# A change to a kernel

A Trainium2 kernel in raw Bass. Each change is traced through the code before it is run; then its result is given, and at the end why.

## The inputs

From the reference program:

~~~python
D_MODEL = 2048
BATCH = 1
SEQ = 512
DEPTH = 1
MEM_LEN = 256
MIX_W = D_MODEL
LRU_W = MIX_W // 4
LRU_BLOCKS = 4
LRU_CONV = 4
LRU_C = 8.0
ML_W = 3 * MIX_W // 8
ML_HEADS = 4
ML_DH = ML_W // ML_HEADS
ML_QKV_BLOCK = 4
ML_CONV = 4
ML_CHUNK = 128
MO_W = MIX_W - LRU_W - ML_W
MO_HEADS = 6
MO_DH = MO_W // MO_HEADS
MOBA_BLOCK = 256
MOBA_TOPK = 3
MOBA_Q_CHUNK = 16
XA_HEADS = 4
XA_DH = 128
XA_W = XA_HEADS * XA_DH
RMS_EPS = 1e-6
LN_EPS = 1e-5
NEG_INF = -1e30
SPLIT_SIZES = (LRU_W, LRU_W, ML_W, ML_W, ML_W, ML_HEADS, ML_HEADS, MO_W, MO_W, MO_W, MO_W)
IN_COLS = sum(SPLIT_SIZES)
SPLIT_POINTS = tuple(int(v) for v in np.cumsum(SPLIT_SIZES)[:-1])
N_MEM = 256
EPS = 1e-6
NEG = -1e30
POOL_WINDOWS = (2, 4, 8, 16)
POOL_GROUPS = 4
POOL_GW = D_MODEL // 8
POOL_W = POOL_GROUPS * POOL_GW
SWA_CONFIGS = ((128, 1), (512, 4), (2048, 16))
SWA_GROUPS = 3
SWA_HPG = 4
SWA_HEADS = SWA_GROUPS * SWA_HPG
HEAD_DIM = 128
SWA_QKV = SWA_HEADS * HEAD_DIM
BLK = 128
GLA_HEADS = 4
def setup_inputs(seed=0):
    out = dict(first_inputs(seed))
    for name, value in second_inputs(seed + 1).items():
        if name != "x":
            out[name + "_2"] = value
    return out
def setup_inputs(seed=0):
    import zlib
    import numpy as np
    out = dict(_drawn_inputs(seed))
    spreads = {}
    factors = {'lru_ba': 8.0,
     'lru_bx': 8.0,
     'ml_conv_b': 3.846,
     'ml_bi': 8.0,
     'ml_norm_g': 5.972,
     'xa_norm_g': 8.0,
     'mem_norm_g': 8.0,
     'g_mem_2': 8.0,
     'pool_scale_2': 21.849,
     'w_alpha_2': 4.757,
     'b_alpha_2': 8.0,
     'g_gla_2': 8.0,
     'w_br_swa_2': 3.183}
    for name, (base, spread) in spreads.items():
        noise = np.random.default_rng([zlib.crc32(name.encode()), seed]).standard_normal(out[name].shape)
        drawn = base * np.exp(spread * noise) if base else spread * noise
        out[name] = jnp.asarray(drawn.astype(out[name].dtype))
    for name, factor in factors.items():
        out[name] = (out[name] * factor).astype(out[name].dtype)
    return out
~~~

## The kernel

This version passes the check below. Parts that the changes do not touch are left out, as marked.

~~~python
from contextlib import ExitStack
import concourse.bass as bass
from concourse import mybir
ALU = mybir.AluOpType
ACT = mybir.ActivationFunctionType
AX = mybir.AxisListType.X
F32 = mybir.dt.float32
F32R = mybir.dt.float32r
U32 = mybir.dt.uint32
P = 128
T = 512
NT = T // P
D = 2048
# ... lines 14 to 70 left out
class Events:
    def __init__(self, sem, names):
        self.sem, self.names = sem, names.split()
# ... lines 74 to 78 left out
        self.eng, self.sem, self.base, self.n = eng, sem, 0, 0
# ... lines 80 to 87 left out
        self.before = self.base + self.n
# ... lines 89 to 92 left out
def build(nc, a, out, stop=None):
    with ExitStack() as ctx:
        base = (nc.sbuf_base + 63) // 64 * 64
        place = [base]
        def take(size):
            at = place[0]
            place[0] += (size + 63) // 64 * 64
            return at
        def at(name, shape, offset, dt=F32):
            return nc.alloc_sbuf_tensor_at(name, shape, dt, offset=offset)
        def keep(name, shape, dt=F32):
# ... lines 104 to 106 left out
            return at(name, shape, take(n), dt)
        class Region:
            def __init__(self, *stretches):
                self.stretches = [list(s) for s in stretches]
            def __call__(self, name, shape, dt=F32):
# ... lines 112 to 115 left out
                for s in self.stretches:
                    if s[0] + n <= s[1]:
                        s[0] += n
                        return at(name, shape, s[0] - n, dt)
# ... lines 120 to 123 left out
        ht_hi = at("ht_hi", [P, KT, T], ht_hi_at, F32R)
        ht_lo = at("ht_lo", [P, KT, T], ht_lo_at, F32R)
# ... lines 126 to 129 left out
        xy = at("xy", [P, KT, T], xy_at)
        kv1_at = take(8192)
        k1, v1 = at("k1", [P, 4, M], kv1_at), at("v1", [P, 4, 2, P], kv1_at + 4096)
        kv2_at = take(8192)
        k2, v2 = at("k2", [P, 4, M], kv2_at), at("v2", [P, 4, 2, P], kv2_at + 4096)
# ... lines 135 to 148 left out
            return ctx.enter_context(nc.psum_tensor(name, [P, 512], F32))
        proj = [psum("proj0"), psum("proj1")]
        S = [psum(f"s{i}") for i in range(4)]
        TB = [psum("t0"), psum("t1")]
        def sem(name):
            return ctx.enter_context(nc.semaphore(name))
        raw_ready = [sem(f"raw_ready{i}") for i in range(RING)]
        mem_half_ready = sem("mem_half_ready")
        hi_done, lo_done, half_done = sem("hi_done"), sem("lo_done"), sem("half_done")
        part_done = sem("part_done")
        bank_free = [sem("bank_free0"), sem("bank_free1")]
        ht_ready, yh_ready = sem("ht_ready"), sem("yh_ready")
        dve_chain, act_chain = sem("dve_chain"), sem("act_chain")
        dve_phase, act_phase = sem("dve_phase"), sem("act_phase")
        norms_in, params_in, consts_built = sem("norms_in"), sem("params_in"), sem("consts_built")
        mem_in = [[sem(f"mem{x}_in{c}") for c in range(4)] for x in range(2)]
        x_in, weights_in = [sem(f"x_in{t}") for t in range(NT)], sem("weights_in")
        spilled, out_done = sem("spilled"), sem("out_done")
        tile_in = [sem("tile_in0"), sem("tile_in1")]
        def events(name, names):
            return Events(sem(name), names)
        x_spill = nc.dram_tensor("x_spill", (KT, P, T), F32, kind="Internal").ap()
        x3_spill = nc.dram_tensor("x3_spill", (T, D), F32, kind="Internal").ap()
        def wait(eng, ev, name, task=0):
            eng.wait_ge(ev.sem, ev.value(name, task))
        pro = Region((m_at, m_end))
        mem_tok = pro("mem_tok", [P, 4, D])
        x_t = at("x_t", [P, KT, T], m_at)
        stack = [pro(f"stack{i}", [P, P]) for i in range(3)]
        lru_wa, lru_wx = pro("lru_wa", [P, 4, P]), pro("lru_wx", [P, 4, P])
        x_tok = at("x_tok", [P, NT, D], xy_at)
        r_in = small[:, 32:40]
        r_mem, r_x = pro("r_mem", [P, T]), pro("r_x", [P, T])
        mlg_raw, mlg_w = pro("mlg_raw", [P, KT, 8]), pro("mlg_w", [P, KT * 16 + 112], F32R)
        unread = at("unread", [P, D], kv1_at)
        r_diag = at("r_diag", [P, 8, P], kv2_at)
        x_n = [at(f"x_n{i}", [P, T], kv2_at + 4096 + 2048 * i) for i in range(2)]
        lru = Region((m_at, m_at + 32768))
        l_xp = lru("l_xp", [P, 3 + T])
        l_w = lru("l_w", [P, 2, P])
        l_xc, l_tr, l_ti, l_t, l_rd, l_q, l_a, l_s, l_h, l_tz, l_sz = [
            lru(f"l_{n}", [P, T]) for n in "xc tr ti t rd q a s h tz sz".split()]
        ml = Region((m_at, m_at + 27648), (m_at + 32768, m_end))
        mb = Region((m_at + 27648, m_at + 32768))
        m_up, m_uc = ml("m_up", [P, 3 + T]), ml("m_uc", [P, T])
        m_q, m_k = ml("m_q", [P, 4, T]), ml("m_k", [P, 3, T])
        m_h = ml("m_h", [P, NT, 2, ML_DH])
        m_e = [at("m_e0", [P, 1280], xy_at + 10 * 2048), ml("m_e1", [P, 1280])]
        m_bd = mb("m_bd", [P, 3, 3, P])
        m_neg = mb("m_neg", [P, P])
        m_v = ml("m_v", [P, NT, 2, ML_DH + 1])
        m_sm = ml("m_sm", [P, 72])
        m_wd, m_bdmask = at("m_wd", [P, 3, 6, 4], xy_at + 7 * 2048), at("m_bdmask", [P, P], xy_at + 8 * 2048)
        mr = Region((xy_at + 10 * 2048, xy_at + 16 * 2048))
        r_ig, r_f, r_b, r_r = [mr(f"r_{n}", [P, T]) for n in "ig f b r".split()]
        m_g, m_gc = mr("m_g", [P, T]), mr("m_gc", [P, NT, P])
        m_vc = m_uc
        mo = Region((m_at, m_end))
        a_v, a_q, a_k, a_vt, a_z = [mo(f"a_{n}", [P, T]) for n in "v q k vt z".split()]
        a_l, a_pt = mo("a_l", [P, 1280]), mo("a_pt", [P, NT, T])
        a_st = mo("a_st", [P, 12])
        a_strip = mo("a_strip", [P, T])
        nrm = Region((m_at, m_end))
        n_acc, n_sq, n_x0, n_x1, n_rstd, n_t0, n_t1 = [
            nrm(f"n_{n}", [P, T]) for n in "acc sq x0 x1 rstd t0 t1".split()]
        b_q = nrm("b_q", [P, T])
        b_st = [nrm(f"b_st{i}", [P, 12]) for i in range(2)]
        b_l = [nrm("b_l0", [P, 1024]), at("b_l1", [P, 1024], m_at + 8192)]
        b_pt = nrm("b_pt", [P, 1024])
        o_at = m_at + 13 * 2048 + 64
        behind_x3 = Region((o_at, m_end))
        o_hi, o_lo = behind_x3("o_hi", [P, 4, T], F32R), behind_x3("o_lo", [P, 4, T], F32R)
        n_ss = behind_x3("n_ss", [P, 48])
# ... lines 222 to 228 stand in the diff
        g_kkt, g_at, g_mask = [gl(f"g_{n}", [P, NT, P]) for n in "kkt at mask".split()]
        g_keep = gl("g_keep", [P, T // 2])
        g_wh = gl("g_wh", [32, P])
        g_st = gl("g_st", [P, 7, GLA_DV])
        g_z = gl("g_z", [P, 2, T])
        g_o = at("g_o", [P, NT, GLA_DV], gl.stretches[2][0])
        g_kt, g_kk, g_x, g_b, g_e, g_y, g_qt = [gl(f"g_{n}", [P, T]) for n in "kt kk x b e y qt".split()]
        g_lr = gl("g_lr", [32, T])
        g_dec = [small[:, 20:28], small[:, 28:36]]
        g_sq, g_rs = small[:, 36:40], small[:, 44:48]
        mg = Region((m_at + 32768, m_end))
        e_th, e_tmp = [mg("e_th0", [P, T]), mg("e_th1", [P, T])], mg("e_tmp", [P, T])
        yh = at("yh", [P, 8, T], m_at, F32R)
        yl = at("yl", [P, 8, T], m_at + 16384, F32R)
        y_f = at("y_f", [P, 8, T], m_at + 16384)
        sw = Region((m_at + 8192, m_at + 16384), (m_at + 24576, m_end), (kv1_at, kv1_at + 8192))
        w_l, w_pt = sw("w_l", [P, 1920]), sw("w_pt", [P, 2, T])
        w_vt = sw("w_vt", [P, 3, T])
        w_fwd, w_bwd = sw("w_fwd", [P, P]), sw("w_bwd", [P, P])
        w_v, w_q, w_k, w_z = [sw(f"w_{n}", [P, T]) for n in "v q k z".split()]
        w_strip4, w_strip16 = sw("w_strip4", [P, P]), sw("w_strip16", [P, P])
        w_strip1 = sw("w_strip1", [P, M])
        w_st, w_sel, w_spread = sw("w_st", [P, 96]), sw("w_sel", [P, 64]), sw("w_spread", [P, 96])
        w_near, w_far, w_nat = w_st[:, 0:8], w_st[:, 8:24], w_st[:, 24:40]
        w_wt, w_den, w_a, w_ac = w_st[:, 40:52], w_st[:, 52:64], w_st[:, 64:76], w_st[:, 76:84]
        w_top, w_mod4, w_part8 = w_st[:, 84:88], w_st[:, 88:92], w_st[:, 92:96]
        po = Region((m_at + 32768, m_end), (kv1_at, kv1_at + 8192), (kv2_at, kv2_at + 8192))
        p_w = at("p_w", [P, 4, 2, 2, P], kv1_at)
        po.stretches.pop(1)
        p_u = [po(f"p_u{i}", [P, 16 + T]) for i in range(2)]
        p_s = [po(f"p_s{i}", [P, 16 + T]) for i in range(2)]
        p_p = [po(f"p_p{i}", [P, T]) for i in range(2)]
        p_z, p_rc = po("p_z", [P, T]), po("p_rc", [P, 4, 16])
        mm = Region((m_at + 32768, m_end), (kv1_at, kv1_at + 8192))
        c_q, c_z0, c_z1 = [mm(f"c_{n}", [P, T]) for n in "q z0 z1".split()]
        c_z = [c_z0, c_z1]
        c_st = mm("c_st", [P, 12])
        c_l = at("c_l", [P, 1024], kv1_at)
        c_pt = at("c_pt", [P, 2, T], kv1_at + 4096)
        x3t = at("x3t", [P, NT, D], m_at)
        g_row = at("g_row", [P, D], m_at + 32768)
        y_tok = at("y_tok", [P, NT, D], xy_at)
        y_ss, y_v, y_r = small[:, 20:36], small[:, 36:40], small[:, 44:48]
        r_x3, r_h2 = small[:, 40:44], small[:, 44:48]
        w1, w2 = a["w_in"][0], a["w_in_2"][0]
        x_r = small[:, 38:42]
        HT_X, HT_Y, HT_X1, HT_U, HT_H2, HT_MERGED = range(0, 6 * KT, KT)
        Z_X1 = 1
        YH_XA, YH_GLA, YH_SWA, YH_MEM, YH_POOL, YH_END = 0, 4, 12, 16, 20, 28
        A_MO, A_XA, A_MEM = 0, 6, 10
        def ready(n):
            return not isinstance(n, int) or n > 0
        def classes(t):
            return t.rearrange("p (i c b) -> p b c i", c=4, b=4)
        def need(eng, s, n):
            if ready(n):
                eng.wait_ge(s, n)
        att_s, att_l, att_e, att_p, att_c = [sem(f"att_{n}") for n in
                                             "scores logits exps probs_t probs_copied".split()]
        att_o, att_ok, att_y, att_vt, att_vc = [sem(f"att_{n}") for n in
                                                        "out out_kept y v_t v_copied".split()]
        att_k, att_rc, att_w = [sem(f"att_{n}") for n in "k sums_inverted weighted".split()]
        norm_sum, norm_root, norm_t, norm_hi = [sem(f"norm_{n}") for n in "sum root t hi".split()]
        norm_sq, norm_acc = sem("norm_sq"), sem("norm_acc")
        par_pe, par_dve = sem("par_pe"), sem("par_dve")
        mem_t = [sem("mem_t0"), sem("mem_t1")]
        mem_hi, mem_ready = sem("mem_hi"), [sem("mem_ready0"), sem("mem_ready1")]
        in_ss, in_root, in_rec, in_diag, r_rows, r_mem_kept = [sem(f"in_{n}") for n in "ss root rec diag rows mem_kept".split()]
        r_x_kept, k1_kept = sem("in_x_kept"), sem("k1_kept")
        xt_pe, xt_x = sem("xt_pe"), sem("xt_x")
        lru_pe, lru_act, lru_dve = events("lru_pe", "gates"), events("lru_act", "z i t root"), \
            events("lru_dve", "xc s y")
        mlg_in, mlg_hi, mlg_ready, mlg_done = [sem(f"mlg_{n}") for n in "in hi ready done".split()]
        mlg_pe, mlg_act, mlg_dve = events("mlg_pe", "gates g"), events("mlg_act", "ln rows gc"), \
            events("mlg_dve", "rows")
        ml_pe = events("ml_pe", "qk0 v0 qk1 v1 qk2 la0 lb0 v2 o0 la1 o1 sa0 sb0 sc0 lb1 num0 o2 sa1 sb1 sc1 num1 "
                       "y0 y1 y2")
        ml_act = events("ml_act", "th0 q0 th1 vt0 q1 th2 vt1 q2 o0 f0 d0 vt2 o1 f1 d1 o2 z0 z1 root z2")
        ml_dve = events("ml_dve", "uc0 k0 v0 uc1 k1 v1 uc2 k2 v2 ot0 ot1 ea0 eb0 ec0 h0 ot2 ea1 eb1 ec1 h1 hn y")
        gla_pe = events("gla_pe", "kk at kv o ot")
        gla_wh, gla_zp, gla_ln, gla_bc, gla_ex = [sem(f"gla_{n}") for n in "wh zp ln bc ex".split()]
        gla_act = events("gla_act", "z0 z1 sq root hi0 hi1")
        gla_kkt_done, gla_qt = sem("gla_kkt_done"), sem("gla_qt")
        gla_dve = events("gla_dve", "kt kk at st o")
        gla_yd = events("gla_yd", "y0 y1")
# ... lines 314 to 320 stand in the diff
        swa_act = events("swa_act", "e2 w z n0 n1 n2 n3 c0 c1 c2 c3")
        mem_act = events("mem_act", "z")
        moz_act = events("moz_act", "z")
        merge_th = [sem("merge_th0"), sem("merge_th1")]
        pool_pe, pool_act, pool_dve = events("pool_pe", "mix"), events("pool_act", "z0 hi0 z1 hi1"), \
            events("pool_dve", "p y0 y1")
        ml_gate, ml_conv, ml_var = events("ml_gate", "rows"), sem("ml_conv"), sem("ml_var")
        yh_f, yh_hi = [sem(n) for n in "yh_f yh_hi".split()]
        merged_done, lru_c, lru_lam = sem("merged_done"), sem("lru_c"), sem("lru_lam")
        n_x = [n_x0, n_x1]
        gate_rows, gate_sel = xy[:, 9, :], small[:, 40:48]
        m_hf = m_h[:].rearrange("p c h d -> p (c h d)")
        ML_AT = (0, 512, 1024, 896)
        def m_ew(hh, kt, t, n=1):
            at0 = ML_AT[kt] + (t - kt) * P
            return m_e[hh][:, at0:at0 + n * P]
        def m_out(hh, t):
            return S[2 * hh + t // 2][:, t % 2 * 256:t % 2 * 256 + ML_DH + 1]
        m_hr = m_h[:].rearrange("p c h d -> p c (h d)")
        m_mv = m_sm[:, 32:48].rearrange("p (k s) -> p k s", s=2)
        y2_pe, y2_act, y2_dve = sem("y2_pe"), sem("y2_act"), sem("y2_dve")
        fin_ss, fin_root, fin_rstd, fin_out = sem("fin_ss"), sem("fin_root"), sem("fin_rstd"), sem("fin_out")
        x3_in, x3_scaled, g_row_in = sem("x3_in"), sem("x3_scaled"), sem("g_row_in")
        NPAR_DMA = sum(len(x) for x in STACKS[1:]) + 2
        CONSTS = 7 + len(MO_SLOPES) + len(SWA_SLOPES)
        BANKS = [S, [proj[0], proj[1], TB[0], TB[1]]]
        VB = [[TB[0], TB[1], proj[0], proj[1]], S]
        MEM_V, MEM_K, X_BANK = [proj, S[0:2]], [TB, S[2:4]], [proj[0], proj[1], TB[0], TB[1]]
        OUT_PARTS = [(t, c, c + n) for t, n in enumerate((1024, 1024, 1024, T)) for c in range(0, D, n)]
        def th(b, j):
            return 4 * b + j + 1
        def gla_kv(c):
            bank = (S[1], S[2], S[3], TB[1])[2 * (c % 2) + c // 4]
            x = (c // 2) % 2
            return bank[:, x * GLA_DV:(x + 1) * GLA_DV]
        named = {"mix_norm_g": a["mix_norm_g"][0], "xa_norm_g": a["xa_norm_g"][0],
                 "mem_norm_g": a["mem_norm_g"][0], "final_norm_g": a["final_norm_g"],
                 "g_pre": a["g_pre_2"][0], "g_post": a["g_post_2"][0], "g_mem": a["g_mem_2"][0],
                 "lru_conv_w": a["lru_conv_w"][0].rearrange("j c -> (j c)"), "lru_conv_b": a["lru_conv_b"][0],
                 "lru_ba": a["lru_ba"][0], "lru_bx": a["lru_bx"][0], "lru_lambda": a["lru_lambda"][0],
                 "ml_conv_w": a["ml_conv_w"][0].rearrange("j c -> (j c)"), "ml_conv_b": a["ml_conv_b"][0],
                 "ml_norm_g": a["ml_norm_g"][0], "pool_scale": a["pool_scale_2"][0],
                 "b_alpha": a["b_alpha_2"][0], "g_gla": a["g_gla_2"][0],
                 "b_merge": a["b_merge_2"][0].rearrange("b c -> (b c)")}
        def stack_rows(eng, s, part=slice(None)):
            rows, r = [], 0
            for name, n in STACKS[s]:
                rows.append((name, r, n))
                r += n
            for name, r, n in rows[part]:
                eng.dma_start(stack[s][r:r + n, :], named[name].rearrange("(k p) -> k p", p=P)).then_inc(
                    params_in if s else norms_in, 16)
        block = ctx.enter_context(nc.Block())
        @block.sync
        def _(sp):
            def half(b, j, src, n=P, ks=8, off=0, s=None):
                slot = j % RING
                if s is None:
                    need(sp, lo_done, th(b, j) - RING)
                dst = raw[:, slot, :].rearrange("p (k n) -> p k n", n=P)[:, off:off + ks, 0:n]
                sp.dma_start(dst, src.rearrange("(k p) n -> p k n", p=P)).then_inc(
                    raw_ready[slot] if s is None else s, 16)
            def unit(b, j, w, c):
                half(b, j, w[0:1024, bass.ds(c, P)])
                half(b, j + 1, w[1024:2048, bass.ds(c, P)])
            def loop(name, count, per, body):
                with sp.Fori(1, count + 1) as i:
                    body(H4[name] + (i - 1) * (per // RING), i - 1)
            wkv = [a["xa_wkv"][0], a["w_mem_kv_2"][0]]
            def mem_rows(x, c):
                cc = slice(512 * c, 512 * c + 512)
                sp.dma_start(mem_tok[:, 2 * x:2 * x + 2, cc], a["mem_2" if x else "mem"][0][:, cc].rearrange(
                    "(t p) n -> p t n", p=P)).then_inc(mem_in[x][c], 16)
# ... lines 394 to 542 left out
        def _(pe):
# ... lines 544 to 938 left out
            def x2_rows(g):
                pe.wait_ge(bank_free[0], Q2["xwo"] + 2 * g + 2)
                pe.wait_ge(bank_free[1], Q2["xwo"] + 2 * g + 2)
                for t in range(NT):
                    if g:
                        pe.wait_ge(x3_kept, 4 * g - 3 + t)
# ... lines 945 to 972 left out
            for t in range(2):
                pe.wait_ge(x3_kept, 13 + t)
                v_rows(1, t, range(4))
            pe.wait_ge(x3_kept, 16)
# ... lines 977 to 1234 left out
        def _(act):
# ... lines 1236 to 1258 left out
            act.activation(unread[:, 0:1], ones[:, 0:1], ACT.Square)
# ... lines 1260 to 1267 left out
            def in_square(n):
# ... lines 1269 to 1277 left out
                act.activation(unread[:], src, ACT.Square, accum_out=r_in[:, n:n + 1]).then_inc(in_ss, 1)
# ... lines 1279 to 1323 left out
            def squares(src, dst, n, gain=1.0, added=None):
                need(act, norm_acc, n if added is None else added)
                act.activation(dst, src, ACT.Square, scale=gain).then_inc(norm_sq, 1)
# ... lines 1327 to 1491 left out
            def exps(n, st, l, geo, masked):
                offs = [sum(g[1] for g in geo[:t]) * P for t in range(NT)]
                for t, (b0, nb) in enumerate(geo):
                    act.wait_ge(att_l, n * 4 + t + 1)
                    lt = l[:, offs[t]:offs[t] + nb * P]
                    act.activation(lt, lt if masked else S[t][:, 0:nb * P], ACT.Exp, bias=st[:, t:t + 1],
                                   accum_out=st[:, 4 + t:5 + t]).then_inc(att_e, 1)
# ... lines 1499 to 1564 left out
                for k in ks:
                    act.activation(ht_hi[:, k, :], xy[:, k, :], ACT.Copy, scale=col("xa_norm_g", k)).then_inc(norm_hi, 1)
            i = KT // 2 - 1
            wout_iter(i + H4["wout"], i + Q2["wout"], i, False, us=(0,))
            ahead(i + H4["wout"], 2)
            unit_in(i + H4["wout"], 2)
            x1_highs(range(8))
            ahead(H4["xq"], 0, 1)
            act.wait_ge(bank_free[1], i + Q2["wout"] + 1)
            x1_highs(range(8, 12))
            squares(xy[:, KT - 1, :], n_sq[:], Z_X1 + KT - 1)
            x1_highs(range(12, KT))
            ahead(H4["xq"], 1, 1)
            nt = {"rstd": n_rstd, "t": [n_t0, n_t1]}
            def xa_query(h):
                unit_in(H4["xq"], 2 * h + 1)
                act.wait_ge(att_s, 4 * (A_XA + h))
                act.activation(b_q[:], proj[h % 2][:], ACT.Copy, scale=HEAD_SCALE).then_inc(bank_free[h % 2], 1)
            def xa_exps(h, ts=range(NT)):
                st = b_st[h % 2]
                for t in ts:
                    act.wait_ge(att_l, (A_XA + h) * 4 + 2 * (t // 2) + 2)
                    act.activation(b_l[h % 2][:, t * M:(t + 1) * M], S[XA_SCORES[h][t // 2]][:, t % 2 * M:t % 2 * M + M],
                                   ACT.Exp, bias=st[:, t:t + 1], scale=x_r[:, t:t + 1], accum_out=st[:, 4 + t:5 + t]
                                   ).then_inc(att_e, 1)
            def xa_copies(h, ts):
                for t in ts:
                    act.wait_ge(att_p, (A_XA + h) * 4 + t + 1)
                    act.activation(b_pt[:, t * M:(t + 1) * M], TB[t % 2][:, 0:M], ACT.Copy).then_inc(att_c, 1)
            def xa_high(h):
                act.wait_ge(att_o, A_XA + h + 1)
                act.activation(o_hi[:, h, :], S[XA_OUT[h]][:], ACT.Copy).then_inc(yh_hi, 1)
            def xa_weighted(h):
                weighted(A_XA + h, b_st[h % 2], b_l[h % 2], FULL)
            xa_query(0)
            ahead(H4["xq"], 2)
            act.wait_ge(norm_sum, 1)
            act.activation(x_r, TB[1][:, 0:16].rearrange("p (t c) -> p t c", c=4)[:, :, 0], ACT.Sqrt, scale=1.0 / D,
                           bias=eps_rms).then_inc(norm_root, 1)
            act.dma_start(gf_row[:], a["final_norm_g"].rearrange("(o d) -> o d", o=1).to_broadcast([P, D])).then_inc(gf_in, 16)
            xa_query(1)
            ahead(H4["xq"], 4)
            xa_exps(0)
            xa_weighted(0)
            xa_exps(1)
            xa_weighted(1)
            xa_copies(0, (0, 1))
            xa_query(2)
            xa_copies(0, (2, 3))
            xa_high(0)
            ahead(H4["xq"], 6)
            xa_exps(2)
            xa_weighted(2)
            xa_copies(1, (0, 1))
            xa_query(3)
            xa_copies(1, (2, 3))
            xa_exps(3, (0, 1))
            xa_high(1)
            xa_copies(2, (0, 1))
            xa_exps(3, (2, 3))
            xa_copies(2, (2, 3))
            xa_weighted(3)
            xa_copies(3, (0, 1))
            xa_high(2)
            xa_copies(3, (2, 3))
            xa_high(3)
            act.dma_start(lr_raw[:], w2[:, C_GLR:C_GLR + 16].rearrange("(k p) n -> p k n", p=P)).then_inc(lr_in, 16)
            def x2_square(g, t):
                act.wait_ge(x2_t, 4 * g + t + 1)
                need(act, x2_sq, 4 * g + t)
                act.activation(n_t0[:], S[t][:], ACT.Square, accum_out=n_ss[:, 4 * t + g:4 * t + g + 1]).then_inc(x2_sq, 1)
            def x3_square(g, t):
# ... lines 1637 to 1646 stand in the diff
                elif n == KT - 1:
                    ahead(H4["gv"], 0, 1)
                elif n == KT:
                    ahead(H4["gv"], 1, 1)
                g, s = (n - 5) // 4, (n - 5) % 4
                if n >= 5 and s < 2:
                    x2_square(g, 2 * s)
                    x2_square(g, 2 * s + 1)
                elif n >= 5:
                    x3_square(g, 2 * s - 4)
                    x3_square(g, 2 * s - 3)
                    if s == 2:
                        x3_store(g)
                if n < KT:
                    act.wait_ge(bank_free[n % 2], Q2["xwo"] + n // 2 + 1)
                    act.activation(ht_hi[:, n, :], xy[:, n, :], ACT.Copy, scale=col("g_pre", n)).then_inc(norm_hi, 1)
            for t in range(NT):
                x2_square(3, t)
            for t in range(NT):
                x3_square(3, t)
            x3_store(3)
            act.wait_ge(x2_ms, 1)
            act.activation(small[:, 40:48], small[:, 40:48], ACT.Sqrt).then_inc(x2_root, 1)
            act.wait_ge(lr_in, 16)
            act.activation(lr_w[:, 0:KT * 32].rearrange("p (k n) -> p k n", n=32)[:, :, 0:16], lr_raw[:], ACT.Copy
                           ).then_inc(lr_hi, 1)
# ... lines 1673 to 1678 stand in the diff
            def v_kept(blk):
                for t in range(2):
                    act.wait_ge(gv_done, 4 * blk + t + 1)
                    act.activation(g_vt[:, t, blk * T:blk * T + T], VB[blk][t][:], ACT.Copy, scale=r_h2[:, t:t + 1]
                                   ).then_inc(gv_act, 1)
            for k in range(KT):
                ahead(H4["gv"], k + 2, 1)
                if k == KT - 2:
                    v_kept(0)
# ... lines 1688 to 1694 stand in the diff
                    unit_in(b, j + 1)
                    need(act, bank_free[1], q)
                    act.activation(e_th[t % 2][:], proj[0][:], ACT.Tanh, scale=0.5,
                                   bias=par[:, bass.ds(n + PARAM["b_merge"] + branch * KT, 1)]
                                   ).then_inc(bank_free[0], 1)
                def four(i, last=False):
                    b = i * 3 + b0
                    for t in range(4):
                        if t < 3 or not last:
                            ahead(b, 2 + 3 * t, 3)
                            gate(b, 2 + 3 * t, i * 4 + q0 + t, i * 4 + (t + 1), t + 1)
                if "first" in parts:
                    gate(b0, 0, q0, 0, 0)
                if "rest" in parts:
                    with act.Fori(0, 3) as i:
                        four(i)
                    four(3, True)
                    ahead(b0 + 9, 11, 1)
            def gla_highs(i):
                for x in range(2):
                    wait(act, gla_yd, f"y{x}", i)
                    act.activation(yh[:, 2 * i + x, :], y_f[:, 2 * i + x, :], ACT.Copy).then_inc(gla_act.sem, 1)
            def gla_gate(i, x):
                unit_in(H4["gla"] + 2 * i, 5 + 2 * x)
                act.activation(g_z[:, x, :], proj[x][:], ACT.Tanh, scale=0.5).then_inc(gla_act.sem, 1)
            def gla_root(i):
                wait(act, gla_pe, "o", i)
                for p2 in range(4):
                    o = (S[0], TB[0])[p2 // 2][:, (p2 % 2) * 256:(p2 % 2) * 256 + 256]
                    ins = act.activation(y_f[:, 2 * i + 1, 0:256], o, ACT.Square, accum_out=g_sq[:, p2:p2 + 1])
                    if p2 < 3:
                        link(ins)
                ins.then_inc(gla_act.sem, 1)
                wait(act, gla_act, "sq", i)
                act.activation(g_rs, g_sq, ACT.Sqrt, scale=1.0 / GLA_DV, bias=eps_rms).then_inc(gla_act.sem, 1)
            def gla_kkt(i):
                wait(act, gla_pe, "kk", i)
                act.activation(g_kkt[:], TB[0][:].rearrange("p (c n) -> p c n", n=P), ACT.Copy).then_inc(gla_kkt_done, 1)
            def gla_logs(i):
                act.wait_ge(gla_zp, i + 1)
                link(act.activation(g_x[:], S[3][:], ACT.Identity, bias=col("b_alpha", i)))
                if i < GLA_HEADS - 1:
                    wh_load(i + 1)
                link(act.activation(g_e[:], g_x[:], ACT.Abs))
                link(act.activation(g_e[:], g_e[:], ACT.Exp, scale=-1.0))
                act.activation(g_e[:], g_e[:], ACT.Ln, bias=ones[:, 0:1]).then_inc(gla_ln, 1)
            def gla_exps(i):
                act.wait_ge(gla_bc, i + 1)
                link.inc(act.activation(g_e[:], g_b[:], ACT.Exp, scale=1.0 / 16))
                link.inc(act.activation(g_y[:], g_b[:], ACT.Exp, scale=-1.0 / 16))
                link.inc(act.activation(g_x[:], g_x[:], ACT.Exp, scale=1.0 / 16))
                act.activation(g_dec[i % 2], g_b[:].rearrange("p (c n) -> p c n", n=64)[:, :, 63], ACT.Exp,
                               scale=1.0 / 16).then_inc(gla_ex, 1)
            for i in range(GLA_HEADS):
                last = i == GLA_HEADS - 1
                b = H4["gla"] + 2 * i
                if i:
                    ahead(b, 0)
                    gla_gate(i - 1, 1)
                    unit_in(b, 1)
                    ahead(b, 2)
                    gla_root(i - 1)
                    unit_in(b, 3)
                    ahead(b, 4)
                    gla_highs(i - 1)
                else:
                    ahead(b, 2)
                    gla_logs(0)
                    gla_exps(0)
                    ahead(b, 4)
                if last:
                    gla_kkt(i)
                    gla_gate(i, 0)
# ... lines 1768 to 1787 left out
            def swa_exps(i, g):
                for t in range(NT):
# ... lines 1790 to 1798 left out
                    ins = act.activation(lt, lt, ACT.Exp, bias=top, accum_out=den)
# ... lines 1800 to 1937 left out
            act.dma_start(x3t[:], x3_spill.rearrange("(t p) d -> p t d", p=P)).then_inc(x3_in, 16)
            act.dma_start(g_row[:], a["g_post_2"][0:1, :].to_broadcast([P, D])).then_inc(g_row_in, 16)
            def y2_squares(fb, t):
# ... lines 1941 to 1947 left out
                act.activation(dist[:], BANKS[fb % 2][t][:], ACT.Square, accum_out=y_ss[:, 4 * t + fb:4 * t + fb + 1]
# ... lines 1949 to 1970 left out
        def _(dve):
# ... lines 1972 to 2313 left out
                    dve.wait_ge(norm_hi, ht0 + k + 1)
                    hi = ht_hi[:, k, :].bitcast(F32)
                    if scale is None:
                        ins = dve.tensor_tensor(ht_lo[:, k, :], x[:, k, :], hi, SUB)
                    else:
                        ins = dve.scalar_tensor_tensor(ht_lo[:, k, :], x[:, k, :], scale, hi, MUL, SUB)
                    ins.then_inc(ht_ready, 1)
            lows(xy, HT_Y, None, range(8))
            moba_gate(MO_HEADS - 1)
            lows(xy, HT_Y, None, range(8, KT - 1))
            moba_y(MO_HEADS - 1)
            lows(xy, HT_Y, None, range(KT - 1, KT))
            dve.wait_ge(ht_ready, HT_Y + KT)
            phase_end()
            dve.memset(n_acc[:], 0.0).then_inc(norm_acc, 1)
            def x1_tile(b, i, u):
                n = i * 2 + u
                unit_in(b, 2 * u + 1)
                dve.wait_ge(tile_in[u], i * 16 + 16)
                dve.tensor_tensor(xy[:, n, :], proj[u][:], n_x[u][:], ADD).then_inc(bank_free[u], 1)
            def x1_sum(n):
                dve.wait_ge(norm_sq, n + 1)
                dve.wait_ge(norm_acc, n + Z_X1)
                dve.tensor_tensor(n_acc[:], n_acc[:], n_sq[:], ADD).then_inc(norm_acc, 1)
            def x1_lows(ks):
                for k in ks:
                    dve.wait_ge(norm_hi, HT_X1 + k + 1)
                    dve.scalar_tensor_tensor(ht_lo[:, k, :], xy[:, k, :], col("xa_norm_g", k), ht_hi[:, k, :].bitcast(F32),
                                             MUL, SUB).then_inc(ht_ready, 1)
            with dve.Fori(0, KT // 2 - 1) as i:
                for u in range(2):
                    x1_tile(i + H4["wout"], i, u)
                    x1_sum(i * 2 + u)
            i = KT // 2 - 1
            x1_tile(i + H4["wout"], i, 0)
            x1_sum(KT - 2)
            x1_lows(range(8))
            x1_tile(i + H4["wout"], i, 1)
            x1_lows(range(8, 12))
            x1_sum(KT - 1)
            x1_lows(range(12, KT))
            dve.wait_ge(norm_root, 1)
            link(dve.reciprocal(x_r, x_r))
            def rounded(y, hi, lo, y_from):
                dve.wait_ge(yh_hi, y_from)
                dve.tensor_tensor(lo, y, hi.bitcast(F32), SUB).then_inc(yh_ready, 1)
            def xa_logits(h):
                st = b_st[h % 2]
                for x in range(2):
                    dve.wait_ge(att_s, (A_XA + h) * 4 + 2 * x + 2)
                    two = S[XA_SCORES[h][x]][:].rearrange("p (t n) -> p t n", n=M)
                    link(dve.tensor_reduce(st[:, 2 * x:2 * x + 2], two, AX, MAX, negate=True))
                    dve.tensor_tensor(st[:, 2 * x:2 * x + 2], st[:, 2 * x:2 * x + 2], x_r[:, 2 * x:2 * x + 2], MUL
                                      ).then_inc(att_l, 2)
            def xa_inverted(h):
                inverted(A_XA + h, b_st[h % 2])
            def xa_low(h):
                rounded(S[XA_OUT[h]][:], o_hi[:, h, :], o_lo[:, h, :], h + 1)
            xa_logits(0)
            xa_inverted(0)
            xa_logits(1)
            xa_inverted(1)
            xa_low(0)
            xa_logits(2)
            xa_inverted(2)
            xa_logits(3)
            xa_low(1)
            xa_inverted(3)
            xa_low(2)
            xa_low(3)
            dve.sem_inc(att_ok, XA_HEADS)
            dve.sem_inc(yh_f, XA_HEADS)
            link.inc(dve.memset(lr_w[:, KT * 32:].bitcast(F32), 0.0))
# ... lines 2387 to 2396 stand in the diff
                                         MUL, SUB).then_inc(ht_ready, 1)
            for n in range(KT):
                g, s = (n - 5) // 4, (n - 5) % 4
                if n >= 5 and s < 2:
                    x3_rows(g, 2 * s)
                    x3_rows(g, 2 * s + 1)
                if n % 2:
                    unit_in(H4["xwo"], n // 2)
                else:
                    dve.wait_ge(part_done, n // 2 + 1)
                dve.tensor_tensor(xy[:, n, :], proj[n % 2][:], xy[:, n, :], ADD).then_inc(bank_free[n % 2], 1)
                if n:
                    u_low(n - 1)
            for t in range(NT):
                x3_rows(3, t)
            u_low(KT - 1)
            dve.wait_ge(x2_sq3, 16)
            ms = small[:, 40:48]
            link(dve.tensor_reduce(ms, n_ss[:, 0:32].rearrange("p (t g) -> p t g", g=4), AX, ADD))
            link(dve.tensor_scalar(ms, ms, 1.0 / D, None, MUL))
            link(dve.tensor_scalar(r_x3, r_x3, RMS_EPS, None, ADD))
            dve.scalar_tensor_tensor(r_h2, r_x3, RMS_EPS, r_h2, MUL, ADD).then_inc(x2_ms, 1)
            dve.wait_ge(x2_root, 1)
            link(dve.reciprocal(ms, ms))
            for t in range(NT):
                dve.tensor_scalar(n_diag[:, t, :], ident[:], r_h2[:, t:t + 1], None, MUL).then_inc(h2_diag, 1)
# ... lines 2423 to 2428 stand in the diff
            for c in range(1, 4):
                link.inc(dve.tensor_copy(g_mask[:, c, :], gm))
            link.inc(dve.memset(g_at[:], 0.0))
            link(dve.memset(g_keep[:], 1.0))
            link(dve.memset(g_keep[:].rearrange("p (c n) -> p c n", n=64)[:, :, 0:1], 0.0))
            def v_kept(blk):
                for t in range(2, NT):
                    if blk == 1 and t == NT - 1:
                        unit_in(H4["gv"], KT - 1)
                    else:
                        dve.wait_ge(gv_done, 4 * blk + t + 1)
                    dve.tensor_scalar(g_vt[:, t, blk * T:blk * T + T], VB[blk][t][:], r_h2[:, t:t + 1], None, MUL
                                      ).then_inc(gv_dve if blk else bank_free[t - 2], 1)
            dve.wait_ge(r_kept, 1)
            t = [n_t0, n_t1]
            for k in range(KT):
                if k == KT - 2:
                    v_kept(0)
                dve.wait_ge(half_done, th(H4["gv"], k))
                if k >= 2:
                    dve.wait_ge(ht_ready, HT_H2 + k - 1)
                dve.scalar_tensor_tensor(t[k % 2][:], xy[:, k, :], col("g_pre", k), n_rstd[:], MUL, MUL).then_inc(norm_t, 1)
                if k:
                    low(t, KT, HT_H2, k - 1)
            low(t, KT, HT_H2, KT - 1)
            v_kept(1)
            dve.wait_ge(glr_done, 1)
            dve.tensor_copy(g_lr[:], TB[1][0:32, :]).then_inc(glr_kept, 1)
            def gla_gate(i, x):
                wait(dve, gla_act, f"z{x}", i)
                link(dve.scalar_tensor_tensor(g_z[:, x, :], g_z[:, x, :], 1.0, proj[x][:], ADD, MUL))
                dve.sem_inc(bank_free[x], 1)
            def gla_state(i):
                wait(dve, gla_pe, "kv", i)
                for c in range(7):
                    src = gla_kv(c)
                    if c == 0:
                        link(dve.tensor_copy(g_st[:, 0, :], src))
                    else:
                        ins = dve.scalar_tensor_tensor(g_st[:, c, :], g_st[:, c - 1, :], g_dec[i % 2][:, c:c + 1], src, MUL, ADD)
                        if c < 6:
                            link(ins)
                ins.then_inc(gla_dve.sem, 1)
            def gla_y(i):
                wait(dve, gla_act, "root", i)
                link(dve.reciprocal(g_rs, g_rs))
                link(dve.tensor_scalar(g_rs, g_rs, 0.5, None, MUL))
                for p2 in range(4):
                    o = (S[0], TB[0])[p2 // 2][:, (p2 % 2) * 256:(p2 % 2) * 256 + 256]
                    ins = dve.tensor_scalar(g_o[:, p2, :], o, g_rs[:, p2:p2 + 1], None, MUL)
                    if p2 < 3:
                        link.inc(ins)
                ins.then_inc(gla_dve.sem, 1)
            def gla_tiles(i):
                wait(dve, gla_pe, "ot", i)
                for x in range(2):
                    dve.scalar_tensor_tensor(y_f[:, 2 * i + x, :], S[1 + x][:], col("g_gla", 2 * i + x), g_z[:, x, :],
                                             MUL, MUL).then_inc(gla_yd.sem, 1)
                for x in range(2):
                    wait(dve, gla_act, f"hi{x}", i)
                    y = y_f[:, 2 * i + x, :]
                    dve.tensor_tensor(yl[:, 2 * i + x, :], y, yh[:, 2 * i + x, :].bitcast(F32), SUB).then_inc(yh_ready, 1)
            def gla_decay(i):
                dve.wait_ge(gla_ln, i + 1)
                link(dve.scalar_tensor_tensor(g_x[:], g_x[:], 0.0, g_e[:], MIN, SUB))
                for h in range(2):
                    tt = slice(h * 256, h * 256 + 256)
                    link.inc(dve.tensor_tensor_scan(g_b[:, tt], g_keep[:], g_x[:, tt], 0.0, MUL, ADD))
                dve.wait_ge(dve_chain, link.base + link.n)
                b8 = g_b[:].rearrange("p (c n) -> p c n", n=64)
                dve.tensor_tensor(g_x[:].rearrange("p (c n) -> p c n", n=64), b8[:, :, 63:64].to_broadcast([P, 8, 64]),
                                  b8, SUB).then_inc(gla_bc, 1)
            gla_decay(0)
            for i in range(GLA_HEADS):
# ... lines 2503 to 2528 left out
                wait(dve, gla_pe, "at", i)
# ... lines 2530 to 2811 left out
~~~

## The check

Each version is built for the chip and then run in the instruction-level simulator with its race detector on. The run must end, and the outputs must be finite and agree with the reference within bounds. A version can fail by a data race, a semaphore race, a deadlock, NaN or inf, wrong values, a read of memory that it has not written, or a refusal by the build. The simulator fills memory that was never written with NaN and refuses most reads of bytes that still belong to an earlier tile. The race detector takes semaphore waits and drains, with what follows from them, as order. Queue order serves between TensorE's matmuls and transposes, except in the row-tile case below; on another engine it does not order a compute instruction's write after an earlier compute instruction's read, whatever the distance. It also counts as data races, when nothing orders them, two engines on one PSUM bank and 32-partition quadrant, reads included; two matmuls from different row tiles of one tiling mode into one bank and quadrant; and two Pool instructions in which different Q7 cores both read or both write the same 16 partitions, the cores being counted from each operand's start partition. A wait on an engine's compute instruction covers its earlier compute instructions. Most reads of SBUF or PSUM bytes last written under another tensor's name are refused, padding included.

## Change 1, to the kernel above

~~~diff
--- before.py
+++ after.py
@@ -222,7 +222,7 @@
         gf_row = at("gf_row", [P, D], m_at)
         lr_at = m_at + 7 * 2048
         lr_raw, lr_w = at("lr_raw", [P, KT, 16], lr_at), at("lr_w", [P, KT * 32 + 96], lr_at + 1024, F32R)
-        x3u = at("x3u", [P, NT, T], lr_at + 4096 + 64)
+        x3u = [at("x3u0", [P, NT, T], kv1_at), at("x3u1", [P, NT, T], lr_at + 4096 + 64)]
         n_diag = at("n_diag", [P, NT, P], o_at)
         g_vt = at("g_vt", [P, NT, GLA_HEADS * GLA_DV], xy_at)
         gl = Region((kv1_at, kv1_at + 8192), (m_at + 32768, m_end), (xy_at + 16384, xy_at + 32768))
@@ -314,7 +314,8 @@
         lr_in, lr_hi, lr_ready, glr_done, glr_kept = [sem(n) for n in "lr_in lr_hi lr_ready glr_done glr_kept".split()]
         gv_done, gv_act, gv_dve = sem("gv_done"), sem("gv_act"), sem("gv_dve")
         gf_in, x2_t, x2_sq, x2_sq3 = [sem(n) for n in "gf_in x2_t x2_sq x2_sq3".split()]
-        x3_kept, x3_out, x2_ms, x2_root = [sem(n) for n in "x3_kept x3_out x2_ms x2_root".split()]
+        x3_kept, x2_ms, x2_root = [sem(n) for n in "x3_kept x2_ms x2_root".split()]
+        x3_out = [sem("x3_out0"), sem("x3_out1")]
         h2_diag, r_pe, r_kept = [sem(n) for n in "h2_diag r_pe r_kept".split()]
         swa_pe = events("swa_pe", "s00 s01 s02 s03 s1 s2 natural back p0 p1 p2 p3 o")
         swa_dve = events("swa_dve", "l00 l01 l02 l03 l1 l2 spread top shares shared back")
@@ -1637,10 +1638,10 @@
                 act.wait_ge(x3_kept, 4 * g + t + 1)
                 need(act, x2_sq3, 4 * g + t)
                 k = 16 + 4 * t + g
-                act.activation(n_t1[:], x3u[:, t, :], ACT.Square, accum_out=n_ss[:, k:k + 1]).then_inc(x2_sq3, 1)
+                act.activation(n_t1[:], x3u[g % 2][:, t, :], ACT.Square, accum_out=n_ss[:, k:k + 1]).then_inc(x2_sq3, 1)
             def x3_store(g):
                 act.wait_ge(x3_kept, 4 * g + 4)
-                act.dma_start(x3_spill[:, g * T:g * T + T].rearrange("(t p) d -> p t d", p=P), x3u[:]).then_inc(x3_out, 16)
+                act.dma_start(x3_spill[:, g * T:g * T + T].rearrange("(t p) d -> p t d", p=P), x3u[g % 2][:]).then_inc(x3_out[g % 2], 16)
             for n in range(KT + 1):
                 if n % 2 == 0 and n < KT:
                     ahead(H4["xwo"], n // 2, 1)
@@ -1673,6 +1674,7 @@
             def wh_load(i):
                 for r in range(2):
                     act.dma_start(g_wh[16 * r:16 * r + 16, :], a["w_alpha_2"][0][:, i * P:(i + 1) * P]).then_inc(gla_wh, 16)
+            act.wait_ge(x3_out[0], 32)
             wh_load(0)
             act.wait_ge(r_pe, 1)
             act.activation(n_rstd[:], S[3][:], ACT.Copy).then_inc(r_kept, 1)
@@ -1688,7 +1690,7 @@
                 act.wait_ge(norm_t, KT + k + 1)
                 act.activation(ht_hi[:, k, :], nt["t"][k % 2][:], ACT.Copy).then_inc(norm_hi, 1)
             v_kept(1)
-            act.wait_ge(x3_out, 64)
+            act.wait_ge(x3_out[1], 32)
             def merge(name, branch, parts=("first", "rest")):
                 b0, q0 = H4[name], Q2[name]
                 def gate(b, j, q, n, t):
@@ -2387,10 +2389,10 @@
             dve.wait_ge(gf_in, 16)
             def x3_rows(g, t):
                 dve.wait_ge(x2_sq, 4 * g + t + 1)
-                if g and t == 0:
-                    dve.wait_ge(x3_out, 16 * g)
-                    dve.wait_ge(x2_sq3, 4 * g)
-                dve.tensor_tensor(x3u[:, t, :], S[t][:], gf_row[:, g * T:g * T + T], MUL).then_inc(x3_kept, 1)
+                if g > 1 and t == 0:
+                    dve.wait_ge(x3_out[g % 2], 16 * (g // 2))
+                    dve.wait_ge(x2_sq3, 4 * g - 4)
+                dve.tensor_tensor(x3u[g % 2][:, t, :], S[t][:], gf_row[:, g * T:g * T + T], MUL).then_inc(x3_kept, 1)
             def u_low(k):
                 dve.wait_ge(norm_hi, HT_U + k + 1)
                 dve.scalar_tensor_tensor(ht_lo[:, k, :], xy[:, k, :], col("g_pre", k), ht_hi[:, k, :].bitcast(F32),
@@ -2423,6 +2425,7 @@
             dve.wait_ge(lr_hi, 1)
             hi16 = lr_w[:, 0:KT * 32].rearrange("p (k n) -> p k n", n=32)
             dve.tensor_tensor(hi16[:, :, 16:32], lr_raw[:], hi16[:, :, 0:16].bitcast(F32), SUB).then_inc(lr_ready, 1)
+            dve.wait_ge(x3_out[0], 32)
             gm = g_mask[:, 0, :]
             link(dve.tensor_scalar(gm, dist[:, T - P:T], 0.0, None, ALU.is_ge))
             link(dve.memset(g_mask[0:64, 0, 64:P], 0.0))
~~~

### Trace

1. Hunks in order.
   - Tensors: `x3u` becomes two [P, NT, T] F32 tensors of 8192 bytes each, `x3u0` at `kv1_at` and `x3u1` at the old place.
   - Semaphores: `x3_out` becomes `x3_out0` and `x3_out1`.
   - ACT `x3_square` and `x3_store` index by `g % 2`.
   - ACT gains a wait `x3_out[0] >= 32` before `wh_load(0)`.
   - The ACT wait for 64 after `v_kept(1)` becomes `x3_out[1] >= 32`.
   - DVE `x3_rows`: waits only at g > 1, with new values, and a new destination.
   - DVE gains `x3_out[0] >= 32` before the `g_mask` writes.

2. Placement. `kv1_at = take(8192)`, and `x3u0` needs 4·512·4 = 8192 bytes, so it ends exactly where `k2` begins. `x3u1` begins at m_at + 14336 + 4160 = m_at + 18496 and ends at m_at + 26688, which is `o_at` = 13·2048 + 64. `lr_w` ends at lr_at + 1024 + 608·4 = lr_at + 3456, below it. No footprint grows, since kv1 was already reserved.

3. Is kv1 still live when `x3u0` is first written? It holds `k1` and `v1`, the keys and values of the cross attention. The first writer is `x3_rows(0, 0)`, which waits `x2_sq >= 1`. ACT's `x2_square(0, 0)` increments it after `x2_t >= 1`, a PE signal on the transposes into S[0]. The `xy` tiles they transpose hold products over all four heads' `o_hi`/`o_lo`, and head 3's output comes from PE reads of `v1`. The Trainium skill's TensorE page says that matmuls start and complete in program order, and a wait on an engine's compute instruction covers its earlier compute instructions, so PE's reads of `k1` and `v1` are finished. The writes that filled them preceded those reads. The second memory attention has its own `k2`, `v2`; `c_l`, `p_w` and the `sw` tensors in kv1 belong to later phases. The write is ordered.

4. DVE trips.
   - g=0 writes `x3u0` rows 0..3 and g=1 writes `x3u1` rows 0..3, both without a reuse wait; each is the first use of its buffer. For `x3u1`, could removal of the g=1 wait expose anything older? At g=0 the old code wrote these bytes with no reuse wait, and `x2_sq` ordered them after the XA tensors there; g=1 comes later, with `x2_sq >= 5`.
   - g=2 waits `x3_out[0] >= 16·1` and `x2_sq3 >= 4`: store 0 complete, squares of g=0 done.
   - g=3 waits `x3_out[1] >= 16·1` and `x2_sq3 >= 8`: store 1 complete, squares of g=1 done.
   The values match the accesses exactly.

5. Can a shared semaphore reach 16 by a mixture of two stores? The DMA page warns that two DMAs in flight on one semaphore can fill each other's count. Store 2 is issued after `x3_kept >= 12`, which needs `x3_rows(2, 3)`, itself after DVE's wait for store 0. Store 3 likewise follows `x3_kept >= 16`, after DVE's wait for store 1. Each semaphore therefore has one DMA in flight, and 32 means both landed. Stores 0 and 1 may overlap, but use different semaphores, buffers and columns of `x3_spill`.

6. Does the removed g=1 wait also order PSUM or scratch? S[t] is read by ACT `x2_square(g, t)`, then by DVE after `x2_sq >= 4g+t+1`; PE rewrites it for the next g only after `x3_kept >= 4g-3+t`, which is 1..4 for g=1. That chain needs no `x2_sq3`. `n_t1` is rewritten by ACT under `need(act, x2_sq3, 4 * g + t)`, unchanged; DVE writes it only after waiting `x2_sq3 >= 16`.

7. Progress. ACT performs squares of x2 for g=0 at n=5,6, stores 0 and squares x3 at n=7,8; g=1 uses n=9..12, g=2 n=13..16, g=3 after the loop. DVE reaches g=2 at n=13 needing store 0 and four x3 squares from n=7,8. Those n=7,8 actions need `x3_kept` up to 4, which DVE gave at n=5,6. DVE's g=3 after the loop needs work from n=11,12. Neither wait points forward. Store 2 is issued at n=15, store 3 after the loop, so both totals of 32 are reachable.

8. Reuse of kv1 by GLA. With GLA_DV 256, as the 256-wide slices indicate, the first stretch takes `g_kkt`, `g_at`, `g_mask` (2048 bytes each), `g_keep` 1024 and `g_wh` 512: 7680 of 8192; `g_st` at 7168 goes elsewhere. All five now overlap `x3u0`.
   - DVE's `g_mask`, `g_at`, `g_keep` writes come after `x2_sq3 >= 16` (ACT reads done, and through them DVE's own row writes) and the added `x3_out[0] >= 32` (store reads done).
   - `wh_load(0)` is issued after `x2_ms >= 1`, which follows DVE's `x2_sq3 >= 16`, and after the added ACT wait. Later `wh_load` calls stand behind it.
   - `g_kkt` is written by ACT in `gla_kkt`, after both waits. An early DMA overwriting unsent x3 columns is excluded.

9. Reads by name. `x3_square(g, t)` waits `x3_kept >= 4g+t+1` and reads row t of the buffer just written under that same handle; `x3_store(g)` waits `4g+4`, all four rows. For g=2 they read `x3u0`, which nothing else has written since. `g_mask`, `g_keep` and `g_at` are written in full before use as before: the 64-row memset follows the full write of its block.

10. Reuse of `x3u1` and of the spill. The next overlap is `y_f` and `yl` at m_at + 16384. ACT's first write there, `gla_root`, is after `x3_out[1] >= 32`; DVE's `gla_tiles` follows ACT's `root`. The final load of `x3_spill` is issued by ACT, after its waits on both semaphores, so all four column blocks have landed.

11. Build legality. The DVE operands are unchanged in shape, with PSUM and SBUF inputs and an SBUF output. ACT squares SBUF into SBUF, and stores come from 128 partitions. One semaphore is added; the printed declarations plus a small ring are below the 256 on the core, of which some are reserved. Names `x3u0`, `x3u1`, `x3_out0` and `x3_out1` collide with nothing printed.

12. Forecast: the riskiest new access is the overwrite of `x3u0` by GLA's constants and `g_wh` while store 2 may still read it, and `x3_out[0] >= 32` on both DVE and ACT closes it. Entry into kv1 is closed by the PE to ACT to DVE chain through `x2_t` and `x2_sq`. The left-out lines could hold another user of `kv1`. The version is expected to pass.

Verdict before the run: it passes the check (chance of passing: 90 in 100).

### Result

The version passed the check.

## Why change 1 passed

A near version failed with a data race:

~~~text
RaceCondition: Single-core race (core 0)
WRITE(g_mask_148) without proper synchronization with prior op READ(x3u0_142) that updates x3_out0 to 32, but this WRITE only waited on x3_out0 >= 16. The prior op is SDMA packets on HWDGE queue of Activation (qActDynamicHW) engines 0,1,2,3,4,5,6,7,8,9,10,11,12,13,14,15 (#35 on engine 0).
Prior Instruction I-15384 : ACT DMACopy wait:S[x3_kept]>=12 out=[dt.float32@x3_spill_set+1024:[[2048, 128], [262144, 4], [1, 512]]] in=[dt.float32@x3u0_142_set:[[2048, 128], [512, 4], [1, 512]]] queue=qActDynamicHW mode=Copy oob_is_err=True cce_op=AluOpType.bypass single_packet=False ant_dge_precooked=True  update:S[x3_out0]+=16
[cut]
~~~

From that version to this one:

~~~diff
--- before.py
+++ after.py
@@ -2426,4 +2426,5 @@
             hi16 = lr_w[:, 0:KT * 32].rearrange("p (k n) -> p k n", n=32)
             dve.tensor_tensor(hi16[:, :, 16:32], lr_raw[:], hi16[:, :, 0:16].bitcast(F32), SUB).then_inc(lr_ready, 1)
+            dve.wait_ge(x3_out[0], 32)
             gm = g_mask[:, 0, :]
             link(dve.tensor_scalar(gm, dist[:, T - P:T], 0.0, None, ALU.is_ge))
~~~

The riskiest place is the new home of `x3u0` at `kv1_at`. The `gl` region starts on the same 8192 bytes, so `g_mask` lies over rows that store 2 may still be sending.

`x3_store(2)` reads `x3u[0]` and brings `x3_out[0]` to 32. In `x3_rows`, DVE waits on this semaphore only at g=2, for 16, which covers store 0. At g=3 it waits on `x3_out[1]`. The waits `x2_sq3 >= 16`, `x2_root` and `lr_hi` cover ACT compute, and ACT signals all of them before its own new `x3_out[0]` wait, so none carries the DMA's completion. Only `dve.wait_ge(x3_out[0], 32)` ahead of `gm` orders the mask, `g_at` and `g_keep` writes after store 2. ACT's own wait does the same for `wh_load(0)`.

The near version lacked exactly the DVE line. Its message names WRITE `g_mask_148` against READ `x3u0_142` by the ACT DMACopy. That DMA waits `x3_kept>=12` and writes `x3_spill` at +1024, which is g=2; the write "only waited on x3_out0 >= 16".

The deciding rule comes from the message and the DMA page: a DMA's source is free for reuse once its full completion count has been waited for. Store 0's 16 says nothing about store 2.

On a chip. No chip run of this version is shown, and a pass in the simulator leaves that open.

The trace in hindsight. The forecast was right. Step 8 decided it: it placed `g_kkt`, `g_at`, `g_mask`, `g_keep` and `g_wh` (7680 bytes) over `x3u0` and found the added wait on both DVE and ACT. Steps 4, 5 and 7 recount correctly: 16 and `x2_sq3 >= 4` at g=2, 16 and 8 at g=3, store 2 at n=15.

Step 3 rested on left-out PE lines for the contraction over all heads, for `x2_t` and for the last reads of `k1` and `v1`; step 8 inferred a `GLA_DV` of 256; step 11 guessed the ring size. The pass settles for the checker that entry into kv1 is ordered and that the build accepts the layout. The near run confirms the overlap of `g_mask` with `x3u0`.

To carry over. When a double-buffered DMA source moves onto bytes that a later phase reuses, check that each engine first writing there has waited for that buffer's last store, or for a signal that another engine sent after its own wait for it, as DVE does here with ACT's `root` for `x3u1`; the in-loop reuse wait covers only an earlier one.
